# A change to a kernel

A Trainium2 kernel in raw Bass. Each change is traced through the code before it is run; then its result is given, and at the end why.

## The inputs

From the reference program:

~~~python
D_MODEL = 1024
BATCH = 1
SEQ = 512
DEPTH = 2
N_MIXERS = 3
N_A = len(range(0, DEPTH, N_MIXERS))
N_B = len(range(1, DEPTH, N_MIXERS))
N_C = len(range(2, DEPTH, N_MIXERS))
N_SUBLAYERS = 3
N_MOD = 3
CONV_WIDTH = 31
N_HEADS = 16
HEAD_DIM = D_MODEL // N_HEADS
Q_BLOCK = 128
POOL_WINDOWS = (2, 4, 8, 16)
POOL_GROUPS = len(POOL_WINDOWS)
POOL_GROUP_DIM = D_MODEL // POOL_GROUPS
D_FF = ((8 * D_MODEL // 3 + 127) // 128) * 128
EPS = 1e-6
kernel_name = "hybrid_conv_stickbreak_pool_macaron"
_drawn_inputs = setup_inputs
def setup_inputs(seed: int = 0) -> dict:
    key = jax.random.key(seed)
    ks = jax.random.split(key, 26)
    n = lambda k, shape, s: jax.random.normal(k, shape, jnp.float32) * s
    D, F, G = D_MODEL, D_FF, POOL_GROUP_DIM
    return {
        "x": n(ks[0], (BATCH, SEQ, D), 1.0),
        "c": n(ks[1], (BATCH, D), 1.0),
        "cond_w": n(ks[2], (D, D), D ** -0.5),
        "cond_b": n(ks[3], (D,), 0.02),
        "ada_w": n(ks[4], (DEPTH, D, N_SUBLAYERS * N_MOD * D), 0.1 * D ** -0.5),
        "ada_b": n(ks[5], (DEPTH, N_SUBLAYERS * N_MOD * D), 0.02),
        "norm_g": 1.0 + n(ks[6], (DEPTH, N_SUBLAYERS, D), 0.02),
        "ffn_w1": n(ks[7], (DEPTH, 2, D, F), D ** -0.5),
        "ffn_w3": n(ks[8], (DEPTH, 2, D, F), D ** -0.5),
        "ffn_w2": n(ks[9], (DEPTH, 2, F, D), F ** -0.5),
        "a_w_in": n(ks[10], (N_A, D, 2 * D), D ** -0.5),
        "a_b_in": n(ks[11], (N_A, 2 * D), 0.02),
        "a_dw": n(ks[12], (N_A, CONV_WIDTH, D), CONV_WIDTH ** -0.5),
        "a_dw_b": n(ks[13], (N_A, D), 0.02),
        "a_ln_g": 1.0 + n(ks[14], (N_A, D), 0.02),
        "a_ln_b": n(ks[15], (N_A, D), 0.02),
        "a_w_out": n(ks[16], (N_A, D, D), D ** -0.5),
        "a_b_out": n(ks[17], (N_A, D), 0.02),
        "b_w_qkv": n(ks[18], (N_B, D, 3 * D), D ** -0.5),
        "b_q_g": 1.0 + n(ks[19], (N_B, HEAD_DIM), 0.02),
        "b_k_g": 1.0 + n(ks[20], (N_B, HEAD_DIM), 0.02),
        "b_w_o": n(ks[21], (N_B, D, D), D ** -0.5),
        "p_w": n(ks[22], (N_C, POOL_GROUPS, G, G), G ** -0.5),
        "p_b": n(ks[23], (N_C, POOL_GROUPS, G), 0.02),
        "p_scale": 1.0 + n(ks[24], (N_C, D), 0.1),
    }
def setup_inputs(seed=0):
    import zlib
    import numpy as np
    out = dict(_drawn_inputs(seed))
    spreads = {}
    factors = {'cond_b': 8.0,
     'a_b_in': 4.394,
     'a_ln_g': 4.194,
     'a_ln_b': 4.71,
     'a_b_out': 2.816,
     'b_q_g': 8.0,
     'b_k_g': 22.63}
    for name, (base, spread) in spreads.items():
        noise = np.random.default_rng([zlib.crc32(name.encode()), seed]).standard_normal(out[name].shape)
        drawn = base * np.exp(spread * noise) if base else spread * noise
        out[name] = __import__('jax').numpy.asarray(drawn.astype(out[name].dtype))
    for name, factor in factors.items():
        out[name] = (out[name] * factor).astype(out[name].dtype)
    return out
~~~

## The kernel

This version passes the check below. Parts that the changes do not touch are left out, as marked.

~~~python
from contextlib import ExitStack
import numpy as np
import concourse.bass as bass
from concourse import mybir
F32 = mybir.dt.float32
F32R = mybir.dt.float32r
U32 = mybir.dt.uint32
ALU = mybir.AluOpType
ACT = mybir.ActivationFunctionType
P = 128
S = 512
D = 1024
F = 2816
KD = D // P
KF = F // P
HF = KF // 2
W = 31
PB = [5] * 6 + [6] * 2
TV = [W - 4 * b for b in PB]
PB_AT = [4 * sum(PB[:c]) for c in range(KD)]
PBM = max(PB)
PIVOT = 4
LAG = 2
CENTRED = {6: (0, 1, 2, 3, 4), 7: (5,)}
HEADS = 16
HD = D // HEADS
EPS = 1e-6
EXP_LN_SET = 6
NEG = -1.0e30
SIGNLESS = 0x7FFFFFFF
SLAB = KD * 2 * P
DOWN = HF * P
GW = 512
NFFN = 4
PIECE = [slice(512, 1280), slice(0, 512)]
QL = S + (S - P) + P + (S - 2 * P)
N_UP = [0, 50, 88, 142]
N_DOWN = [n + KF for n in N_UP]
N_CONV = N_DOWN[0] + 2 * KD
N_OUT = N_CONV + KD
N_QKV = N_DOWN[2] + 2 * KD
N_WO = N_QKV + 12
assert N_UP[1] == N_OUT + 4 and N_UP[2] == N_DOWN[1] + 2 * KD and N_UP[3] == N_WO + 4
VEC = {}
# ... lines 45 to 49 left out
NVEC = _at
START = [0, 1, 4, 5, 2, 3]
START_AT = [(0, 1), (2, 3), (4, 5), (6, 7), (8, 9), (0, 1)]
START_USE = [1, 1, 1, 1, 1, 2]
STEP0 = 1
Q_FFN = [6, 20, 31]
Q_BODIES = [11, 11, 7, 0]
Q_DOWN = 17
ENTRY = {0: 0, 1: 1, 3: 2, 4: 3, 5: 4, 6: 5}
FIRST = {0: N_UP[0], 1: N_CONV, 3: N_UP[1], 4: N_UP[2], 5: N_QKV, 6: N_UP[3]}
FFN_ENTRY = [0, 3, 4, 6]
FFN_TURN = [ENTRY[m] for m in FFN_ENTRY]
MODS = {0: (0, 0), 1: (0, 1), 3: (0, 2), 4: (1, 0), 5: (1, 1), 6: (1, 2)}
def trunk(nc, x_in, up_in, down_in, mix_in, ada_in, vec_in, dw_in, dwb_in, con_in, ind_in, sel_in, out):
    ctx = ExitStack()
    with ctx:
        def sb(name, shape, dt=F32):
            return ctx.enter_context(nc.sbuf_tensor(name, shape, dt))
        def sem(name):
            return ctx.enter_context(nc.semaphore(name))
        x = sb("x", [P, KD, S])
        with nc.sbuf_tensor("stk0", [P, 6, S], F32R) as stk0:
            pass
        act_tmp = sb("act_tmp", [P, 2, S])
        with nc.sbuf_tensor("sq_tmp", [P, 2, S], F32) as sq_tmp:
            pass
        parts = sb("parts", [P, 2, S], F32R)
        ss = sb("ss", [P, S])
        ada_acc = sb("ada_acc", [P, GW])
        fac_hi, fac_lo = parts[:, 0, :], parts[:, 1, :]
        ident = sb("ident", [P, P])
        ones = sb("ones", [P, P])
        ones_r = sb("ones_r", [P, P], F32R)
        st_r = sb("st_r", [P, 4], F32R)
# ... lines 84 to 91 left out
        st = sb("st", [P, 32])
        eps_col = st[:, 22:23]
# ... lines 94 to 98 left out
        with ExitStack() as scope:
            def ov(name, shape, dt=F32):
                return scope.enter_context(nc.sbuf_tensor(name, shape, dt))
# ... lines 102 to 140 left out
            ov("pad_f", [P, 2 * (KF - KD) * S - 2 * S])
            up_tmp = [ov(f"up_tmp{i}", [P, S])[:, :] for i in range(2)]
        with ExitStack() as scope:
            ov("pad_d", [P, 3 * SLAB])
            sel = ov("sel", [P, KD, P], F32R)
            y = ov("y", [P, 4, S])
            y_hi = ov("y_hi", [P, S], F32R)
            y_lo = ov("y_lo", [P, S], F32R)
            sel_f = ov("sel_f", [P, KD, P])
            con_f = ov("con_f", [P, 4, P])
            ind = ov("ind", [P, KD, 32])
            sq_qk = ov("sq_qk", [P, 2, S])
        stk = [stk0, stk1]
        K_HI, K_LO, Q_HI, Q_LO = range(4)
        ps = ctx.enter_context(nc.psum_tensor("ps", [P, 8, S], F32))
        pair = [[ps[:, 0, :], ps[:, 1, :]], [ps[:, 2, :], ps[:, 3, :]]]
        down_ps = [ps[:, 4, :], ps[:, 5, :]]
        row = ps[:, 6, :]
        ada_ps = ps[:, 7, 0:8]
        ada_rows = ps[:, 7, 0:P].rearrange("p (n r) -> p n r", n=4)
        ada_t = ps[:, 7, P:2 * P]
        mean_row = ps[:, 7, :]
        pivot_row = ps[:, 6, :]
        ln_sq, ln_sum = ps[:, 4, 0:4], ps[:, 0, 0:4]
        pivot_ps = ps[:, 7, 0:4]
        pivot_col, off_sq = st[:, 24:28], st[:, 28:32]
        zps = ps[:, :, :].rearrange("p b s -> p (b s)")
        x_in_s = [sem(f"x_in{i}") for i in range(2)]
        vec_s = sem("vec_in")
        stage_s = [sem(f"stage_in{i}") for i in range(10)]
        raw_s = [sem("raw0_in"), sem("raw1_in")]
        ada_s = sem("ada_in")
        dw_s = sem("dw_in")
        con_s = sem("con_in")
        out_s = sem("out_written")
        ones_done = sem("ones_done")
        hi_done = sem("hi_done")
        lo_done = sem("lo_done")
        slab_done = sem("slab_done")
        half_done = sem("half_done")
        ada_step = sem("ada_step")
        ada_col = sem("ada_col")
        ada_sum = sem("ada_sum")
        mod_done = sem("mod_done")
        e_done = sem("e_done")
        sq_done = sem("sq_done")
        ss_step = sem("ss_step")
        pivot_done = sem("pivot_done")
        pivot_kept = sem("pivot_kept")
        cen_done = sem("cen_done")
        lnsum_done = sem("lnsum_done")
        off_step = sem("off_step")
        stat_done = sem("stat_done")
        vec_step = sem("vec_step")
        sqrt_done = sem("sqrt_done")
        fac_step = sem("fac_step")
        facr_step = sem("facr_step")
        gs_done = sem("gs_done")
        gate_done = sem("gate_done")
        rdiag_done = sem("rdiag_done")
        row_done = sem("row_done")
        t_done = sem("t_done")
        hhi_done = sem("hhi_done")
        hsum_done = sem("hsum_done")
        ehi_done = sem("ehi_done")
        elo_done = sem("elo_done")
        e_used = sem("e_used")
        shift_step = sem("shift_step")
        bias_sum = sem("bias_sum")
        bias_done = sem("bias_done")
        fac_kept = sem("fac_kept")
        u0_done = sem("u0_done")
# ... lines 213 to 263 left out
        def vcol(name, i, n=1):
            return vec[:, VEC[name] + i:VEC[name] + i + n]
        def mod(layer, sub, which, i=0, n=KD):
            at = ((layer * 3 + sub) * 3 + which) * KD + i
            return mods[:, at:at + n]
        def f32(ap):
            return ap.bitcast(F32)
        def z_of(t, p):
            base = 3 * S * (t % 2)
            return zps[:, base + PIECE[p].start:base + PIECE[p].stop]
        def spread_bank(b):
            return down_ps[b % 2] if b < KD or b >= 14 else ps[:, 6 + b % 2, :]
        def restack(queue, c, groups):
            queue.wait_ge(u_done, c + 1)
            if c >= 3:
                queue.wait_ge(tapp_done, c - 2)
            n = S + PB[c] - 1
            for g in groups:
                for j in range(4):
                    at = TV[c] + PB[c] * j
                    queue.dma_start(u_blk[32 * j:32 * j + 32, c % 3, g, 0:n],
                                    u[32 * g:32 * g + 32, c % 2, at:at + n]).then_inc(ublk_s[c % 2], 16)
        def h_parts(m):
            return 4 * m + (4 if m > 2 else 0)
        def h_odd_parts(m):
            return 4 * m - (4 if m > 2 else 0)
        def ss_steps(m):
            return 6 * m + (m > 1) + max(0, m - 3)
        def entry(m):
            return (e_hi, e_lo) if m in (3, 6) else (h_hi, h_lo)
        shift_acc = act_tmp[:, 1, 0:2 * P]
        bias_ps = ps[:, 7, 16:18]
        c_wide, e_wide = (ada_acc[:, 32 * KD * i:32 * KD * (i + 1)].rearrange("p (k r) -> p k r", r=32) for i in range(2))
        def wide(ap):
            return ap.rearrange("p (k r) -> p k r", r=1).broadcast_to((P, KD, 32))
        def bias_steps(m):
            return ENTRY[m] + 1 + (2 if m else 0)
        def qk_square(c):
            return (sq_tmp if c % 4 >= 2 else sq_qk)[:, c % 2, :]
        def t_buf(c):
            return (sq_tmp if c % 4 >= 2 else act_tmp)[:, c % 2, :]
        @block.sync
        def _(sp):
            def load(n, src, cols=SLAB):
                if n >= 2:
                    sp.wait_ge(lo_done, n - 1)
                sp.dma_start(raw[n % 2][:, 0:cols], src).then_inc(raw_s[n % 2], 16)
            def load_ada(a):
                sp.wait_ge(ada_step, 4 * a + (STEP0 - 48))
                sp.dma_start(ada_raw[:, :, :].rearrange("p k n -> p (k n)"), ada_in[a, :, :]).then_inc(ada_s, 16)
            def up_loads(j, i, ada):
                for s in range(2):
                    sp.wait_ge(lo_done, N_UP[j] + 2 * i + s + 1)
                    sp.dma_start(raw[s][:, :], up_in[KF * j + 2 * i + 2 + s, :, :]).then_inc(raw_s[s], 16)
                    if ada:
                        load_ada(2 * (Q_FFN[j] + i) + s)
# ... lines 320 to 339 left out
            sp.dma_start(vec[:, :], vec_in).then_inc(vec_s, 16)
            sp.dma_start(ident[:, :], con_in[:, 0, :]).then_inc(vec_s, 16)
            def load_group(n):
                for s in range(2):
                    b, a = START_AT[n][s], 2 * START[n] + s
                    if START_USE[n] == 2:
                        sp.wait_ge(ada_sum, 1)
                    sp.dma_start(stage[b][:, :, :].rearrange("p k n -> p (k n)"), ada_in[a, :, :]).then_inc(stage_s[b], 16)
# ... lines 348 to 416 left out
        def _(pool):
            pool.memset(eps_col, EPS).then_inc(ones_done, 1)
            pool.memset(ones[:, :], 1.0).then_inc(ones_done, 1)
            def squares(m, c):
                if c == 0:
                    return
                pool.wait_ge(sq_done, KD * m + c + 1)
                if c > 1:
                    pool.wait_ge(ss_step, ss_steps(m) + c - 1)
                a = sq_tmp[:, 0, :] if c == 1 else ss[:, :]
                pool.tensor_tensor(ss[:, :], a, sq_tmp[:, c % 2, :], ALU.add).then_inc(ss_step, 1)
            def h_odds(m):
                for c in range(1, KD, 2):
                    pool.wait_ge(hhi_done, KD * m + c + 1)
                    pool.tensor_tensor(h_lo[:, c, :], t_buf(c), f32(h_hi[:, c, :]), ALU.subtract) \
                        .then_inc(h_odd_done, 1)
# ... lines 433 to 436 left out
            def v_add(c):
                pool.wait_ge(v_done, c + 1)
                if c > 1:
                    pool.wait_ge(vsum_step, c - 1)
                if c == PIVOT:
                    pool.wait_ge(pivot_done, 1)
                a = v[:, 0, :] if c == 1 else v_sum[:, :]
                pool.tensor_tensor(v_sum[:, :], a, v[:, c, :], ALU.add).then_inc(vsum_step, 1)
            pool.wait_ge(eye_done, 4)
            pool.wait_ge(dw_s, 32)
            def tap_matrices(c):
                if c >= 2:
                    pool.wait_ge(tapp_done, c - 1)
                n = 4 * PB[c]
                pool.tensor_tensor(
                    taps_w[:, c % 2, 0:n * 32].rearrange("p (t m) -> p t m", t=n),
                    eye_blk[:, :].rearrange("p (t m) -> p t m", t=1).broadcast_to((P, n, 32)),
                    dw_blk[:, PB_AT[c]:PB_AT[c] + n].rearrange("p (t m) -> p t m", m=1).broadcast_to((P, n, 32)),
                    ALU.mult).then_inc(tapw_done, 1)
            def distance_add(c):
                pool.wait_ge(sq_done, KD * 2 + c + 1)
                if c > 1:
                    pool.wait_ge(ss_step, ss_steps(2) + c - 1)
                a = prod[:, 0, :] if c == 1 else ss[:, :]
                pool.tensor_tensor(ss[:, :], a, prod[:, c, :], ALU.add).then_inc(ss_step, 1)
            tap_matrices(0)
            for c in range(KD):
# ... lines 464 to 478 left out
            def split_low(c):
                for k in range(2):
                    pool.wait_ge(qkhi_done, 2 * c + k + 1)
                    pool.tensor_tensor(parted[:, (K_LO, Q_LO)[k], :], qk[:, (KD + c, c)[k], :],
                                       f32(parted[:, (K_HI, Q_HI)[k], :]), ALU.subtract).then_inc(qklo_done, 1)
# ... lines 484 to 489 left out
        def _(act):
            def hi(n, cols=SLAB):
                act.wait_ge(raw_s[n % 2], 16 * (n // 2 + 1))
                if n >= 2:
                    act.wait_ge(slab_done, n - 1)
                act.activation(wsp[n % 2][:, 0, 0:cols], raw[n % 2][:, 0:cols], ACT.Copy).then_inc(hi_done, 1)
            def square(m, c, src, ready, value):
                act.wait_ge(ready, value)
                if c >= 2:
                    act.wait_ge(ss_step, ss_steps(m) + max(1, c - 2))
                act.activation(sq_tmp[:, c % 2, :], src, ACT.Square).then_inc(sq_done, 1)
            def table():
                act.wait_ge(ones_done, 2)
                act.activation(st[:, 20:21], ones[:, 0:1], ACT.Sqrt)
            def root(m):
                if m == 2:
                    act.wait_ge(vec_step, 4 * m + 1)
                    act.activation(st[:, 4:8], st[:, 0:4], ACT.Sqrt).then_inc(sqrt_done, 1)
                    return
                act.wait_ge(stat_done, m + 1)
                act.activation(st[:, 4:8], row[:, 0:4], ACT.Sqrt, bias=eps_col, scale=1.0 / D) \
                    .then_inc(sqrt_done, 1)
            def entry_high(m, c):
                if c == 0:
                    act.wait_ge(gs_done, (m if m < 2 else m - 1) + 1)
                act.activation(entry(m)[0][:, c, :], x[:, c, :], ACT.Copy, scale=gs[:, c:c + 1]).then_inc(ehi_done, 1)
            def h_his(m, layer, sub):
                for c in range(KD):
                    act.wait_ge(t_done, KD * m + c + 1)
                    if entry(m)[0] is h_hi:
                        if c < KD - 1:
                            act.wait_ge(e_used, (KD - 1) * ENTRY[m] + c + 1)
                        else:
                            act.wait_ge(slab_done, FIRST[m] + 1)
                    shift = mod(layer, sub, 0, c, 1)
                    if c % 2:
                        act.activation(t_buf(c), t_buf(c), ACT.Identity, bias=shift).then_inc(hsum_done, 1)
                        act.wait_ge(hsum_done, h_odd_parts(m) + c // 2 + 1)
                        act.activation(h_hi[:, c, :], t_buf(c), ACT.Copy).then_inc(hhi_done, 1)
                    else:
                        act.activation(h_hi[:, c, :], t_buf(c), ACT.Identity, bias=shift).then_inc(hhi_done, 1)
                    if c == 3:
                        hi(FIRST[m] + 2)
            def up_step(j, i, s, split=True, first=None, turn=None):
                n = N_UP[j] + 2 * i + s
                tmp = act_tmp[:, s, :]
                if first is not None:
                    tmp = up_tmp[0]
                    act.wait_ge(u0_done, 2 * ENTRY[first] + 1)
                    act.wait_ge(bias_done, bias_steps(first))
                    act.activation(tmp, tmp, ACT.Silu, bias=b0[:, 0:1]).then_inc(silu_done, 1)
                else:
                    act.wait_ge(slab_done, n + 1)
# ... lines 543 to 596 left out
            def distance(c):
                act.wait_ge(cen_done, c + 1)
                act.activation(prod[:, c, :], prod[:, c, :], ACT.Square).then_inc(sq_done, 1)
            for c in range(KD):
                if c == 0:
                    act.wait_ge(u0_done, 2 * ENTRY[1] + 1)
                    act.wait_ge(bias_done, bias_steps(1))
                    act.activation(prod[:, 0, :], prod[:, 0, :], ACT.Sigmoid, bias=b0[:, 1:2]).then_inc(sig_done, 1)
                else:
                    act.wait_ge(slab_done, N_CONV + c + 1)
# ... lines 607 to 615 left out
                act.wait_ge(u_done, c + 1)
                act.activation(v_odd[:, :], u[:, c % 2, 1:1 + S], ACT.Copy, scale=dw[:, c, 1:2]).then_inc(tap_one, 1)
                restack(act, c, (2, 3))
                for b in CENTRED.get(c, ()):
# ... lines 620 to 624 left out
            for c in range(KD):
                act.wait_ge(t_done, KD * 2 + c + 1)
                act.activation(t_buf(c), t_buf(c), ACT.Silu, scale=vcol("ln_g", c),
                               bias=vcol("ln_b", c)).then_inc(yact_done, 1)
                act.wait_ge(yact_done, c + 1)
                act.activation(h_hi[:, c, :], t_buf(c), ACT.Copy).then_inc(hhi_done, 1)
            def out_steps(n0, m, nxt):
                for i in range(4):
                    if i < 2:
                        hi(n0 + i + 2)
                    elif i == 2:
                        hi(nxt)
                    for d in (2 * i, 2 * i + 1):
                        square(m, d, x[:, d, :], x_done, KD * (m - 2) + d + 1)
                        entry_high(m, d)
                hi(nxt + 1)
# ... lines 641 to 650 left out
            def y_root(g):
                act.wait_ge(yv_done, g + 1)
                act.activation(y[:, 1, :], y[:, 0, :], ACT.Sqrt).then_inc(ysq_done, 1)
            for s in range(12):
                if 0 < s < 11:
# ... lines 656 to 672 left out
            def o_high(c):
                act.wait_ge(av_done, c + 1)
                act.activation(h_hi[:, c, :], ps[:, 6 + c % 2, :], ACT.Copy).then_inc(ohi_done, 1)
            def weights(t, p):
                act.wait_ge(cum_done, 2 * t + p + 1)
                if t >= 4 and p == 0:
                    act.wait_ge(av_done, t // 2 - 1)
                act.activation(a_f[:, t % 4, PIECE[p]], z_of(t, p), ACT.Exp).then_inc(a_done, 1)
            act.add_instruction(mybir.InstLoadActFuncSet(
                name=nc.get_next_instruction_name(), engine=mybir.EngineType.Activation, act_func_set_id=EXP_LN_SET))
            for t in range(HEADS):
                if t == 0:
                    act.wait_ge(bc_done, 2 * KD)
                for p in range(2):
# ... lines 687 to 693 left out
                    else:
                        act.wait_ge(abs_done, t + 1)
                    act.activation(w, w, ACT.Exp, scale=-1.0).then_inc(ln_step, 1)
                    act.wait_ge(ln_step, 5 * t + 2 * p + 2)
                    act.activation(w, w, ACT.Ln, bias=ones[:, 0:1]).then_inc(ln_step, 1)
                    if t >= 1:
                        weights(t - 1, p)
# ... lines 701 to 712 left out
        def _(dve):
            def lo(n, cols=SLAB):
                dve.wait_ge(hi_done, n + 1)
                dve.tensor_tensor(wsp[n % 2][:, 1, 0:cols], raw[n % 2][:, 0:cols], f32(wsp[n % 2][:, 0, 0:cols]), ALU.subtract) \
                    .then_inc(lo_done, 1)
            def ada_half(q, s, buf, acc):
                for k in range(4):
                    a = 8 * q + (STEP0 - 48) + 4 * s + k
                    w = e_col[:, 4 * s + k:4 * s + k + 1]
                    if s == 0 and k == 0:
                        dve.tensor_scalar(acc, buf[:, k, :], w, None, ALU.mult).then_inc(ada_step, 1)
                    else:
                        dve.wait_ge(ada_step, a)
                        dve.scalar_tensor_tensor(out=acc, in0=buf[:, k, :], scalar=w, in1=acc, op0=ALU.mult,
                                                 op1=ALU.add).then_inc(ada_step, 1)
            def ada_take(q, n=None):
                n = q if n is None else n
                dve.wait_ge(ada_sum, n + 1)
                if isinstance(q, int) and q < 2:
                    dst, b = e_pre[:, 4 * q:4 * q + 4], vcol("cond_b", 4 * q, 4)
                else:
                    dst = mods[:, :].rearrange("p (g n) -> p g n", n=4)[:, q - 2, :]
                    b = vcol("ada_b", 0, 144).rearrange("p (g n) -> p g n", n=4)[:, q - 2, :]
                dve.transpose(ada_t, ps[:, 7, 0:P]).then_inc(ada_col, 1)
                dve.wait_ge(ada_col, n + 1)
                dve.tensor_tensor(dst, ada_t.rearrange("p (n r) -> p n r", n=4)[:, :, 0], b, ALU.add).then_inc(mod_done, 1)
            def start_take(n):
                ada_take(START[n], n)
            def centre(c):
                dve.scalar_tensor_tensor(out=v[:, c, :], in0=mean_row, scalar=-1.0 / D, in1=v[:, c, :], op0=ALU.mult,
                                         op1=ALU.add).then_inc(vc_done, 1)
            def factor(m):
                vv, sd, y0, y1 = st[:, 0:4], st[:, 4:8], st[:, 8:12], st[:, 16:20]
                if m == 2:
                    dve.wait_ge(stat_done, m + 1)
                    dve.wait_ge(off_step, 3)
                    dve.scalar_tensor_tensor(out=vv, in0=ln_sq, scalar=1.0 / D, in1=off_sq, op0=ALU.mult,
                                             op1=ALU.subtract).then_inc(vec_step, 1)
                    centre(2)
                    dve.wait_ge(sqrt_done, m + 1)
                else:
                    dve.wait_ge(sqrt_done, m + 1)
                    dve.tensor_scalar(vv, row[:, 0:4], 1.0 / D, EPS, ALU.mult, ALU.add).then_inc(vec_step, 1)
                dve.reciprocal(y0, sd).then_inc(vec_step, 1)
                dve.wait_ge(vec_step, 4 * m + 2)
                dve.tensor_tensor(y1, y0, y0, ALU.mult).then_inc(vec_step, 1)
                dve.wait_ge(vec_step, 4 * m + 3)
                dve.scalar_tensor_tensor(out=y1, in0=y1, scalar=-0.5, in1=vv, op0=ALU.mult, op1=ALU.mult) \
                    .then_inc(vec_step, 1)
                dve.wait_ge(vec_step, 4 * m + 4)
                dve.scalar_tensor_tensor(out=sd, in0=y1, scalar=1.5, in1=y0, op0=ALU.add, op1=ALU.mult) \
                    .then_inc(fac_step, 1)
                dve.wait_ge(fac_step, m + 1)
                dve.tensor_copy(st_r[:, :], sd).then_inc(facr_step, 1)
                for part in range(2):
                    if part == 1:
                        dve.tensor_tensor(y0, sd, f32(st_r[:, :]), ALU.subtract).then_inc(facr_step, 1)
                    dve.wait_ge(facr_step, 2 * m + part + 1)
                    dve.tensor_tensor(
                        (fac_hi, fac_lo)[part].rearrange("p (c m) -> p c m", c=4),
                        ident[:, :].rearrange("p (c m) -> p c m", c=1).broadcast_to((P, 4, P)),
                        (f32(st_r[:, :]), y0)[part].rearrange("p (c m) -> p c m", m=1).broadcast_to((P, 4, P)),
                        ALU.mult).then_inc(rdiag_done, 1)
            def gains(m, layer, sub):
                dve.wait_ge(mod_done, 2 + 18 * layer + 6 * sub + 4 if m else 4)
                dve.scalar_tensor_tensor(out=gs[:, :], in0=mod(layer, sub, 1), scalar=1.0,
                                         in1=vcol("norm_g", (3 * layer + sub) * KD, KD), op0=ALU.add,
                                         op1=ALU.mult).then_inc(gs_done, 1)
            def entry_low(m, c):
                dve.wait_ge(ehi_done, KD * ENTRY[m] + c + 1)
                e = entry(m)
                dve.scalar_tensor_tensor(out=e[1][:, c, :], in0=x[:, c, :], scalar=gs[:, c:c + 1],
                                         in1=f32(e[0][:, c, :]), op0=ALU.mult, op1=ALU.subtract).then_inc(elo_done, 1)
            def shift_sums(m):
                n = FIRST[m]
                if m:
                    dve.wait_ge(raw_s[0], 16 * (n // 2 + 1))
# ... lines 790 to 792 left out
                for k in range(KD):
                    src, w = slab[:, 2 * k * P:2 * (k + 1) * P], mod(*MODS[m], 0, k, 1)
                    if k == 0:
                        dve.tensor_scalar(shift_acc, src, w, None, ALU.mult).then_inc(shift_step, 1)
                    else:
                        dve.wait_ge(shift_step, KD * ENTRY[m] + k)
                        dve.scalar_tensor_tensor(out=shift_acc, in0=src, scalar=w, in1=shift_acc, op0=ALU.mult,
                                                 op1=ALU.add).then_inc(shift_step, 1)
            def keep_bias(m):
                dve.wait_ge(bias_sum, ENTRY[m] + 1)
                if m == 1:
                    for b in range(2):
                        dve.tensor_tensor(b0[:, b:b + 1], bias_ps[:, b:b + 1], vcol("b_in", KD * b), ALU.add) \
                            .then_inc(bias_done, 1)
                    dve.drain().then_inc(bias_done, 1)
                else:
                    dve.tensor_copy(b0[:, :], bias_ps).then_inc(bias_done, 1)
            def first_factor(m, dst, src):
                if src is pair[0][0] or src is pair[0][1]:
                    dve.wait_ge(slab_done, FIRST[m] + 1)
                dve.wait_ge(fac_kept, ENTRY[m] + 1)
                return dve.tensor_tensor(dst, src, ss[:, :], ALU.mult)
            def h_lows(m, layer, sub):
# ... lines 816 to 823 left out
                for c in range(0, KD, 2):
# ... lines 825 to 829 left out
                    for b in (c, c + 1):
# ... lines 831 to 834 left out
                        dve.scalar_tensor_tensor(out=t_buf(b), in0=x[:, b, :], scalar=gs[:, b:b + 1],
                                                 in1=row, op0=ALU.mult, op1=ALU.mult).then_inc(t_done, 1)
                    if c == 4:
                        dve.tensor_copy(ss[:, :], row).then_inc(fac_kept, 1)
                    dve.wait_ge(hhi_done, KD * m + c + 1)
                    dve.scalar_tensor_tensor(out=h_lo[:, c, :], in0=t_buf(c), scalar=mod(layer, sub, 0, c, 1),
# ... lines 841 to 846 left out
            def gate(layer, sub, k, factor_):
                dve.wait_ge(mod_done, 2 + 18 * layer + 6 * sub + 6)
                dve.tensor_scalar(gt[:, :], mod(layer, sub, 2), 1.0, factor_, ALU.add, ALU.mult).then_inc(gate_done, 1)
                dve.wait_ge(gate_done, k)
            def x_add(d, src):
                dve.scalar_tensor_tensor(out=x[:, d, :], in0=src, scalar=gt[:, d:d + 1], in1=x[:, d, :],
                                         op0=ALU.mult, op1=ALU.add).then_inc(x_done, 1)
            def up_step(j, i, s, ada, split=True, take=True, first=None, turn=None, between=None):
                n = N_UP[j] + 2 * i + s
                f = KF * j + 2 * i + (s if turn is None else turn)
                tmp = act_tmp[:, s, :]
                if first is not None:
                    tmp = up_tmp[0]
                    for b in range(2 if first else 0):
                        first_factor(first, up_tmp[b], pair[0][b]).then_inc(u0_done, 1)
                    if first:
                        lo(n + 2)
                    dve.wait_ge(silu_done, f + 1)
                    dve.wait_ge(u0_done, 2 * ENTRY[first] + 2)
                    dve.scalar_tensor_tensor(out=tmp, in0=up_tmp[1], scalar=b0[:, 1:2], in1=tmp, op0=ALU.add,
                                             op1=ALU.mult).then_inc(g_full, 1)
# ... lines 868 to 890 left out
                    def first_half(s):
                        dve.wait_ge(ada_s, 16 * (2 * Q_FFN[0] - 11 + s))
                        ada_half(Q_FFN[0], s, ada_raw, ada_acc[:, :])
# ... lines 894 to 941 left out
            dve.wait_ge(ones_done, 2)
            dve.tensor_copy(ones_r[:, :], ones[:, :]).then_inc(ones_done, 1)
            dve.wait_ge(vec_s, 32)
            dve.tensor_copy(c_wide, wide(vcol("c", 0, KD))).then_inc(ada_step, 1)
# ... lines 946 to 948 left out
            def square_add(c):
                dve.wait_ge(sq_done, c + 1)
                if c > 1:
                    dve.wait_ge(ss_step, c - 1)
                a = sq_tmp[:, 0, :] if c == 1 else ss[:, :]
                dve.tensor_tensor(ss[:, :], a, sq_tmp[:, c % 2, :], ALU.add).then_inc(ss_step, 1)
            for c in range(1, 4):
                square_add(c)
# ... lines 957 to 968 left out
            def tap_steps(c, t):
                return sum(TV[:c]) - c + t - 1
            def taps(c, lo_t, hi_t):
                for t in range(lo_t, hi_t):
# ... lines 973 to 975 left out
                    if t == 0:
                        dve.tensor_scalar(dst, src, w, vcol("dw_b", c), ALU.mult, ALU.add).then_inc(tap_step, 1)
                    elif t >= 2:
                        if t == 3:
# ... lines 980 to 984 left out
            def combine(c):
                dve.wait_ge(tapp_done, c + 1)
                dve.wait_ge(vodd_done, c + 1)
                dve.tensor_tensor(v[:, c, :], v[:, c, :], down_ps[c % 2], ALU.add).then_inc(v_done, 1)
            def from_pivot(c):
                dve.wait_ge(pivot_done, 1)
                dve.wait_ge(v_done, c + 1)
                dve.scalar_tensor_tensor(out=prod[:, c, :], in0=pivot_row, scalar=-1.0 / (PIVOT * P), in1=v[:, c, :],
                                         op0=ALU.mult, op1=ALU.add).then_inc(cen_done, 1)
# ... lines 994 to 996 left out
            for j in range(4):
                b = slice(32 * j, 32 * j + 32)
                dve.tensor_copy(eye_blk[b, :], ident[b, b]).then_inc(eye_done, 1)
            for b in range(2):
                last = dve.memset(u[:, b, 0:W - 1], 0.0)
# ... lines 1002 to 1047 left out
            dve.wait_ge(off_step, 2)
            dve.tensor_scalar(off_sq, off_sq, EPS, None, ALU.subtract).then_inc(off_step, 1)
            factor(2)
            centre(3)
            centre(4)
            dve.wait_ge(row_done, 3)
            for c in range(KD + 1):
                if c < KD:
                    if c >= 4:
                        dve.wait_ge(h_done, h_parts(2) + c - 3)
                    dve.wait_ge(vc_done, c + 1)
                    dve.tensor_tensor(t_buf(c), v[:, c, :], row, ALU.mult).then_inc(t_done, 1)
                if c + 5 < KD:
                    centre(c + 5)
# ... lines 1062 to 1093 left out
            def head_factors(g):
                dve.wait_ge(ind_done, 2 * (g + 1))
                dve.tensor_scalar(y[:, 0, :], ps[:, 6 + g, :], 1.0 / HD, EPS, ALU.mult, ALU.add).then_inc(yv_done, 1)
                dve.wait_ge(ysq_done, g + 1)
                dve.reciprocal(y[:, 2, :], y[:, 1, :]).then_inc(yn_step, 1)
# ... lines 1099 to 1112 left out
            def normalise(b):
                dve.wait_ge(bc_done, b + 1)
                dve.scalar_tensor_tensor(out=qk[:, b, :], in0=qk[:, b, :], scalar=vcol("qk_g", 1) if b >= KD else q_gain,
                                         in1=spread_bank(b), op0=ALU.mult, op1=ALU.mult).then_inc(qkn_done, 1)
            def split_qk(c):
                dve.wait_ge(qkn_done, KD + c + 1 if c < 2 else 2 * KD)
                if c >= 1:
                    dve.wait_ge(stk_s[(c - 1) % 2], 128 * ((c - 1) // 2 + 1))
                dve.tensor_copy(parted[:, K_HI, :], qk[:, KD + c, :]).then_inc(qkhi_done, 1)
                dve.tensor_copy(parted[:, Q_HI, :], qk[:, c, :]).then_inc(qkhi_done, 1)
# ... lines 1123 to 1153 left out
            def magnitude(t):
                dve.wait_ge(z_done, 2 * t + 2)
                dve.tensor_scalar(sp_abs[:, t % 2, PIECE[1]].bitcast(U32), z_of(t, 1).bitcast(U32), SIGNLESS, None,
                                  ALU.bitwise_and).then_inc(abs_done, 1)
            def softplus(t, p):
                w = sp_abs[:, t % 2, PIECE[p]]
                dve.wait_ge(ln_step, 5 * t + 2 * p + 3)
                dve.scalar_tensor_tensor(out=w, in0=z_of(t, p), scalar=0.0, in1=w, op0=ALU.max, op1=ALU.add) \
                    .then_inc(sp_done, 1)
                dve.wait_ge(sp_done, 2 * t + p + 1)
                if t >= 1:
                    dve.wait_ge(cum_done, 2 * t)
                dve.tensor_copy(sp_hi[:, PIECE[p]], w).then_inc(sphi_done, 1)
                dve.wait_ge(sphi_done, 2 * t + p + 1)
                dve.tensor_tensor(sp_lo[:, PIECE[p]], w, f32(sp_hi[:, PIECE[p]]), ALU.subtract).then_inc(splo_done, 1)
            def o_low(c):
                dve.wait_ge(ohi_done, c + 1)
                dve.tensor_tensor(h_lo[:, c, :], ps[:, 6 + c % 2, :], f32(h_hi[:, c, :]), ALU.subtract) \
                    .then_inc(o_done, 1)
# ... lines 1173 to 1204 left out
        def _(pe):
            def triple(dst, a_hi_, a_lo_, b_hi_, b_lo_, start, stop):
                pe.matmul(dst, a_hi_, b_hi_, start=start, stop=False, skip_group_check=True)
                pe.matmul(dst, a_hi_, b_lo_, start=False, stop=False, skip_group_check=True)
                return pe.matmul(dst, a_lo_, b_hi_, start=False, stop=stop, skip_group_check=True)
# ... lines 1210 to 1249 left out
            def first_slab(m):
# ... lines 1251 to 1254 left out
                for k in range(KD):
                    if k == (3 if m else 5):
                        sums(m)
                    if k == 6 and m == 0:
                        start_group(4)
                    if k == (5 if m else 7):
# ... lines 1261 to 1272 left out
            def bias_sums(m):
                pe.wait_ge(shift_step, KD * (ENTRY[m] + 1))
                if m in (1, 4):
                    pe.wait_ge(mod_done, (Q_DOWN + 2 if m == 1 else Q_FFN[1] + 10) + 1)
                for b in range(2):
                    last = pe.matmul(bias_ps[:, b:b + 1], shift_acc[:, b * P:(b + 1) * P], ones[:, 0:1], start=True,
                                     stop=True, skip_group_check=True)
                last.then_inc(bias_sum, 1)
            def two_chunks_in_turn(slot, banks):
                w = wsp[slot]
                for b in range(2):
                    for k in range(KD):
                        at = slice((2 * k + b) * P, (2 * k + b + 1) * P)
                        last = triple(banks[b], w[:, 0, at], w[:, 1, at], h_hi[:, k, :], h_lo[:, k, :],
                                      k == 0, k == KD - 1)
                    last.then_inc((half_done, slab_done)[b], 1)
            def stats(m):
                sums(m)
                spread(m)
            def sums(m):
                def add(src, first, stop, sem_):
                    for c in range(4):
                        last = pe.matmul(row[:, c:c + 1], src[:, c * P:(c + 1) * P], ones[:, 0:1],
                                         start=(first and c == 0), stop=stop, skip_group_check=True)
                    if sem_ is not None:
                        last.then_inc(sem_, 1)
                if m:
                    pe.wait_ge(ss_step, ss_steps(m) + 7)
                    add(ss, True, True, stat_done)
                    return
                pe.wait_ge(ss_step, ss_steps(m) + 6)
                add(ss, True, False, None)
                pe.wait_ge(sq_done, KD * m + KD)
                add(sq_tmp[:, 1, :], False, True, stat_done)
            def spread(m):
                pe.wait_ge(rdiag_done, 2 * m + 1)
                pe.matmul(row, ones_r[:, :], fac_hi, start=True, stop=False)
                pe.wait_ge(rdiag_done, 2 * m + 2)
                pe.matmul(row, ones_r[:, :], fac_lo, start=False, stop=True).then_inc(row_done, 1)
            def ada_reduce(q):
                pe.wait_ge(ada_step, 8 * q + (STEP0 - 40))
                for b in range(4):
                    last = pe.matmul(ada_rows[32 * b:32 * b + 32, :, :], ones[:, 0:32],
                                     ada_acc[:, :].rearrange("p (n b r) -> p n b r", n=4, b=4)[:, :, b, :],
                                     start=True, stop=True, skip_group_check=True)
                last.then_inc(ada_sum, 1)
            def start_group(n):
# ... lines 1320 to 1335 left out
            def up_step(j, i, s, m, ada, at_k=2):
                pe.wait_ge(lo_done, N_UP[j] + 2 * i + s + 1)
                reduce_ = (lambda: ada_reduce(Q_FFN[j] + i - 1)) if ada and s == 1 else None
                two_chunks(s, pair[s], m, reduce_, at_k).then_inc(slab_done, 1)
# ... lines 1340 to 1382 left out
            def conv_in(c):
                if c == 2:
                    third_slab(N_CONV + 2, pair[0], u0_done, 2 * ENTRY[1] + 2)
                    return
                pe.wait_ge(lo_done, N_CONV + c + 1)
                if c > 2:
                    pe.wait_ge(u_done, c - 1)
                if c == 0:
                    first_slab(1).then_inc(slab_done, 1)
                    return
                two_chunks(c % 2, pair[c % 2], 1 if c == 1 else None, pivot if c == PIVOT + LAG else None, 6) \
                    .then_inc(slab_done, 1)
            def token_sums(dst, src, start, stop):
                for b in range(4):
                    last = pe.matmul(dst[:, b:b + 1], src[:, b * P:(b + 1) * P], ones[:, 0:1],
                                     start=(start and b == 0), stop=stop, skip_group_check=True)
                return last
            def pivot():
                pe.wait_ge(vsum_step, PIVOT - 1)
                pe.matmul(pivot_row, ones[:, :], v_sum[:, :], start=True, stop=True)
                token_sums(pivot_ps, v_sum, True, True).then_inc(pivot_done, 1)
            def conv_taps(c):
                pe.wait_ge(tapw_done, c + 1)
                pe.wait_ge(ublk_s[c % 2], 256 * (c // 2 + 1))
                if c >= 2:
                    pe.wait_ge(v_done, c - 1)
                for t in range(PB[c]):
                    for g in range(4):
                        at = (g * PB[c] + t) * 32
                        last = pe.matmul(ps[32 * g:32 * g + 32, 4 + c % 2, :], taps_w[:, c % 2, at:at + 32],
                                         u_blk[:, c % 3, g, t:t + S], start=(t == 0), stop=(t == PB[c] - 1),
                                         skip_group_check=True)
                last.then_inc(tapp_done, 1)
# ... lines 1416 to 1424 left out
            pe.wait_ge(v_done, KD)
            pe.matmul(mean_row, ones[:, :], v[:, KD - 1, :], start=False, stop=True).then_inc(mean_done, 1)
            token_sums(ln_sum, v_sum, True, False)
            token_sums(ln_sum, v[:, KD - 1, :], False, True).then_inc(lnsum_done, 1)
            pe.wait_ge(ss_step, ss_steps(2) + 6)
            token_sums(ln_sq, ss, True, False)
            pe.wait_ge(sq_done, KD * 2 + KD)
            token_sums(ln_sq, prod[:, KD - 1, :], False, True).then_inc(stat_done, 1)
            spread(2)
            for i in range(4):
# ... lines 1435 to 1443 left out
            def head_sums(g):
                pe.wait_ge(con_s, 48)
                pe.wait_ge(qksq_done, 4 * g + 4)
                for j in range(4):
                    last = pe.matmul(ps[32 * j:32 * j + 32, 6 + g // 2, :], ind[:, (4 * g + j) % KD, :],
                                     qk_square(j), start=(g % 2 == 0), stop=(g % 2 == 1), skip_group_check=True)
                last.then_inc(ind_done, 1)
            def head_spread(b):
                pe.wait_ge(y_done, 2 * (b // KD) + 2)
                if 2 <= b < 14:
                    pe.wait_ge(qkn_done, b - 1)
                w = sel[:, b % KD, :]
                pe.matmul(spread_bank(b), w, y_hi[:, :], start=True, stop=False)
                pe.matmul(spread_bank(b), w, y_lo[:, :], start=False, stop=True).then_inc(bc_done, 1)
# ... lines 1458 to 1487 left out
            def span(base, c, q0):
                return slice(base + at_key[c] + q0 - P * c, base + at_key[c] + S - P * c)
# ... lines 1490 to 1513 left out
            def suffix(t, p):
                base = 3 * S * (t % 2)
                blocks = ((1, 2, 3), (0,))[p]
                for part in (sp_hi, sp_lo):
                    pe.wait_ge(sphi_done if part is sp_hi else splo_done, 2 * t + p + 1)
                    for c in blocks:
                        for later in range(c, 4):
                            last = pe.matmul(zps[:, span(base, c, P * later)],
                                             con[:, 2 if later == c else 3, :],
                                             part[:, span(0, later, P * later)],
                                             start=False, stop=(part is sp_lo), skip_group_check=True)
                last.then_inc(cum_done, 1)
            def values(c2):
                pe.wait_ge(a_done, 4 * c2 + 4)
                if c2 >= 2:
                    pe.wait_ge(o_done, c2 - 1)
                for c in range(4):
                    for half in range(2):
                        cols = slice(P * c2 + HD * half, P * c2 + HD * (half + 1))
                        last = pe.matmul(ps[HD * half:HD * half + HD, 6 + c2 % 2, P * c:S], v_f[:, c, cols],
                                         a_f[:, (2 * c2 + half) % 4, span(0, c, P * c)], start=(c == 0), stop=(c == 3),
                                         skip_group_check=True)
                last.then_inc(av_done, 1)
            def keep_clock(n):
                pe.wait_ge(qkn_done, 2 * KD - 2)
                for _ in range(n):
                    pe.matmul(ps[:, 7, :], con[:, 0, :], con[:, :, :].rearrange("p c n -> p (c n)"), start=True,
                              stop=True, skip_group_check=True)
# ... lines 1542 to 1571 left out
def kernel(**inputs):
# ... lines 1573 to 1575 left out
    def cols(v):
        return np.ascontiguousarray(v.reshape(-1, P).T)
    def slabs(w, rows, width):
        w = w.reshape(-1, w.shape[-2] // (rows * P), rows, P, w.shape[-1] // width, width)
        return w.transpose(0, 4, 1, 3, 2, 5).reshape(-1, P, rows * width)
# ... lines 1581 to 1607 left out
    for name, v in (("x_t", x_t), ("up", up), ("down", down), ("mix", mix), ("ada", ada), ("vec", vec), ("dw", dw), ("dw_blk", dw_blk),
# ... lines 1609 to 1611 left out
        args.append(nc.dram_tensor(name + "_d", v.shape, F32, kind="ExternalInput").ap())
    out = nc.dram_tensor("out_t", (P, KD, S), F32, kind="ExternalOutput").ap()
# ... lines 1614 to 1618 left out
~~~

## The check

Each version is built for the chip and then run in the instruction-level simulator with its race detector on. The run must end, and the outputs must be finite and agree with the reference within bounds. A version can fail by a data race, a semaphore race, a deadlock, NaN or inf, wrong values, a read of memory that it has not written, or a refusal by the build. The simulator fills memory that was never written with NaN and refuses most reads of bytes that still belong to an earlier tile.

## Change 1, to the kernel above

~~~diff
--- before.py
+++ after.py
@@ -156,6 +156,8 @@
         pair = [[ps[:, 0, :], ps[:, 1, :]], [ps[:, 2, :], ps[:, 3, :]]]
         down_ps = [ps[:, 4, :], ps[:, 5, :]]
         row = ps[:, 6, :]
+        row_t = ps[:, 6, P:2 * P]
+        row_cols = row_t.rearrange("p (c r) -> p c r", c=4)[:, :, 0]
         ada_ps = ps[:, 7, 0:8]
         ada_rows = ps[:, 7, 0:P].rearrange("p (n r) -> p n r", n=4)
         ada_t = ps[:, 7, P:2 * P]
@@ -191,6 +193,7 @@
         lnsum_done = sem("lnsum_done")
         off_step = sem("off_step")
         stat_done = sem("stat_done")
+        stat_col = sem("stat_col")
         vec_step = sem("vec_step")
         sqrt_done = sem("sqrt_done")
         fac_step = sem("fac_step")
@@ -289,6 +292,8 @@
             return 4 * m - (4 if m > 2 else 0)
         def ss_steps(m):
             return 6 * m + (m > 1) + max(0, m - 3)
+        def stat_cols(m):
+            return m + 1 - (m > 2)
         def entry(m):
             return (e_hi, e_lo) if m in (3, 6) else (h_hi, h_lo)
         shift_acc = act_tmp[:, 1, 0:2 * P]
@@ -506,8 +511,8 @@
                     act.wait_ge(vec_step, 4 * m + 1)
                     act.activation(st[:, 4:8], st[:, 0:4], ACT.Sqrt).then_inc(sqrt_done, 1)
                     return
-                act.wait_ge(stat_done, m + 1)
-                act.activation(st[:, 4:8], row[:, 0:4], ACT.Sqrt, bias=eps_col, scale=1.0 / D) \
+                act.wait_ge(stat_col, stat_cols(m))
+                act.activation(st[:, 4:8], row_cols, ACT.Sqrt, bias=eps_col, scale=1.0 / D) \
                     .then_inc(sqrt_done, 1)
             def entry_high(m, c):
                 if c == 0:
@@ -751,8 +756,11 @@
                     centre(2)
                     dve.wait_ge(sqrt_done, m + 1)
                 else:
+                    dve.wait_ge(stat_done, m + 1)
+                    dve.transpose(row_t, ps[:, 6, 0:P]).then_inc(stat_col, 1)
+                    dve.wait_ge(stat_col, stat_cols(m))
+                    dve.tensor_scalar(vv, row_cols, 1.0 / D, EPS, ALU.mult, ALU.add).then_inc(vec_step, 1)
                     dve.wait_ge(sqrt_done, m + 1)
-                    dve.tensor_scalar(vv, row[:, 0:4], 1.0 / D, EPS, ALU.mult, ALU.add).then_inc(vec_step, 1)
                 dve.reciprocal(y0, sd).then_inc(vec_step, 1)
                 dve.wait_ge(vec_step, 4 * m + 2)
                 dve.tensor_tensor(y1, y0, y0, ALU.mult).then_inc(vec_step, 1)
@@ -768,6 +776,13 @@
                     if part == 1:
                         dve.tensor_tensor(y0, sd, f32(st_r[:, :]), ALU.subtract).then_inc(facr_step, 1)
                     dve.wait_ge(facr_step, 2 * m + part + 1)
+                    if m != 2:
+                        dve.tensor_tensor(
+                            (fac_hi, fac_lo)[part].rearrange("p (b c i) -> p b c i", b=4, c=4),
+                            ident[:, :].rearrange("p (b c i) -> p b c i", b=4, c=1).broadcast_to((P, 4, 4, 32)),
+                            (f32(st_r[:, :]), y0)[part].rearrange("p (b c i) -> p b c i", b=1, i=1).broadcast_to((P, 4, 4, 32)),
+                            ALU.mult).then_inc(rdiag_done, 1)
+                        continue
                     dve.tensor_tensor(
                         (fac_hi, fac_lo)[part].rearrange("p (c m) -> p c m", c=4),
                         ident[:, :].rearrange("p (c m) -> p c m", c=1).broadcast_to((P, 4, P)),
@@ -1291,9 +1306,9 @@
                 spread(m)
             def sums(m):
                 def add(src, first, stop, sem_):
-                    for c in range(4):
-                        last = pe.matmul(row[:, c:c + 1], src[:, c * P:(c + 1) * P], ones[:, 0:1],
-                                         start=(first and c == 0), stop=stop, skip_group_check=True)
+                    for b in range(4):
+                        last = pe.matmul(ps[32 * b:32 * b + 32, 6, 0:P], ones[:, 0:32], src[:, b * P:(b + 1) * P],
+                                         start=first, stop=stop, skip_group_check=True)
                     if sem_ is not None:
                         last.then_inc(sem_, 1)
                 if m:
~~~

### Trace

1. The diff, hunk by hunk.
 - Names `row_t` (bank 6, columns 128:256) and `row_cols` (every 32nd column of it, shape [128, 4]).
 - A semaphore `stat_col`, and the function `stat_cols(m)`.
 - ACT `root(m)`, m≠2: waits on `stat_col` and reads `row_cols` in place of `row[:, 0:4]`.
 - DVE `factor(m)`, m≠2: waits `stat_done`, transposes bank 6 columns 0:128 into `row_t`, waits `stat_col`, reads `row_cols` into `vv`, then waits `sqrt_done`. The read of the sums moves from after that wait to before it.
 - DVE diagonal build, m≠2: a four-dimensional (b c i) form into `fac_hi`/`fac_lo`.
 - PE `sums.add`: four matmuls into bank 6, partitions 32b:32b+32, columns 0:128, with `ones[:, 0:32]` stationary and `start=first` on each.

2. Layout of the sums. With lhsT `ones[:, 0:32]` and rhs `src[:, b*P:(b+1)*P]`, the output [32b+r, j] is the sum over partitions of src[:, 128b+j], the same for every r. For b=0 this holds tokens 0..127 on partitions 0..31; for b=3, tokens 384..511 on partitions 96..127. The VectorE transpose works on independent 32×32 blocks, so `row_t`[32b+i, 32c+r] = in[32b+r, 32c+i], which is token 128b+32c+i. `row_cols`[32b+i, c] takes r=0, so partition 37, column 2 holds token 128+64+5=197. All 128×128 source elements have been written by the four quadrants, so nothing unwritten is transposed.

3. Does the diagonal build undo that layout? `fac[p, 128b+32c+i] = ident[p, 32b+i] * st[p, c]`. `spread` sums over p with ones, giving st[32b+i, c] at column 128b+32c+i. Column 197 is b=1, c=2, i=5 and takes st[37, 2], the token of step 2. The shapes agree: fac gives [128,4,4,32], ident [128,4,1,32] broadcast, st [128,1,4,1] broadcast. Each has three free dimensions, within the three 3-D patterns of the tensor-tensor form. Token order is restored.

4. m=2 keeps the old path: `ln_sq` is filled by `token_sums` as [i, c], and the old `(c m)` diagonal is kept because `continue` applies only when m≠2. The two layouts never mix.

5. Accumulation bits. For m=0, `add(ss, True, False, None)` has start on all four matmuls, then `add(sq_tmp[:, 1, :], False, True, stat_done)` has none. The old code started only c==0 because all four columns shared the same quadrants. Now each matmul owns its own quadrant, and a start clears the bank on the quadrants written, so each quadrant is opened once and the second pass adds. Correct. `spread` later opens the bank anew.

6. Semaphore values. `stat_cols`: m=0→1, 1→2, 3→3, 4→4, 5→5, 6→6, one increment per m≠2, from the transpose alone. `stat_done` still counts m=2, so m+1 stands there. `vec_step`: `vv` gives 4m+1 and the reciprocal 4m+2, both on DVE in the same order as before; the waits 4m+2..4m+4 still fit.

7. Can the waits cycle? ACT now waits for DVE to reach the transpose, and DVE waits for PE's `stat_done`, then for ACT's `sqrt_done`. Inside `factor` this is a chain: PE, DVE, ACT, DVE. Whether DVE needs something that ACT issues after `root` before reaching `factor` depends on `h_lows` and the callers, which are left out; no printed line makes a cycle.

8. Is each operand legal? Matmul output of 32 partitions at 32b has the twin `ada_rows[32 * b:32 * b + 32, :, :]`. A VectorE transpose from bank columns 0:128 to 128:256 of the same bank has the twin in `ada_take`, also followed by a completion wait before the read. Writes are 4-byte fp32 and there is one PSUM input per instruction. Legal.

9. Can PE's `spread` overwrite `row_cols` while ACT or DVE still reads it? PE waits `rdiag_done` 2m+1. DVE increments it after `wait_ge(sqrt_done, m + 1)` and after `vv` has been consumed through the `vec_step` waits. ACT's read ended before `sqrt_done`. That pair is ordered.

10. ACT's and DVE's reads of bank 6. Before the change DVE ran `dve.wait_ge(sqrt_done, m + 1)` and then `dve.tensor_scalar(vv, row[:, 0:4], ...)`, so ACT's read of bank 6 had completed before DVE's began. What orders them now? ACT: `act.wait_ge(stat_col, stat_cols(m))`, then `act.activation(st[:, 4:8], row_cols, ACT.Sqrt, ...)`. DVE: `dve.wait_ge(stat_col, stat_cols(m))`, then `dve.tensor_scalar(vv, row_cols, ...)`. For m=0 both wait for the value 1, which the one transpose raises, and both then read columns 128, 160, 192, 224 of bank 6 on all 128 partitions. The `sqrt_done` wait now comes after DVE's read, and ACT has no wait on `vec_step` for m≠2. Nothing orders the two.

11. Is read against read harmless? In SBUF it would be. In PSUM the Trainium skill's PSUM page states that two different engines on one bank and 32-partition quadrant at once raise a collision, and it names a ScalarE read with a VectorE read among the pairs measured; colliding readers mostly get wrong data. The two reads are released by the same increment, so overlap is the expected schedule, for m=0, 1, 3, 4, 5 and 6.

12. How does the neighbouring code treat this hazard? `o_low` waits `ohi_done` before reading the bank that `o_high` reads. `magnitude` takes `z_of(t, 1)`, which lies in the first bank of its set, while piece 0 starts at column 512, the next bank. The printed readers of a shared bank are serialised or split by bank, so the removed ordering carried weight.

13. Other new accesses. The wider write of bank 6 columns 0:128 follows `ss_step`, hence the previous squares, and the earlier readers of the bank already had to finish. `st[:, 4:8]` is rewritten by ACT after the transpose, behind the previous factor's DVE reads. The added semaphore is one more of the 256 on the core, of which some are reserved.

14. Weighing. The arithmetic, bits, counts and operand forms hold. The one fault found is the pair of unordered reads of bank 6 by ScalarE and VectorE after `stat_col`, first met at m=0. It does not change the data in a model that ignores read-read conflicts, so a pass remains possible if the detector counts only pairs that include a write. On the stated bank rule, the forecast is that the run is refused for a PSUM bank conflict.

Verdict before the run: it fails with a data race (chance of passing: 36 in 100).

### Result

The version failed with a data race.

~~~text
PsumBankConflict: PSUM bank conflict (core 0): Activation READ(ps) and the earlier DVE READ(ps) both use PSUM bank 6, partitions 0-31, and nothing orders them: the earlier instruction is DVE instruction #28 and engine Activation is only synchronized with DVE instructions through #27.
Prior Instruction I-2484 : DVE TensorScalarPtr wait:S[stat_col]>=1 out=[dt.float32@st_set:[[32, 128], [1, 4]]] in=[dt.float32@ps_set+3200:[[4096, 128], [32, 4]], 0.0009765625, 0.000001] op0=AluOpType.mult reverse0=False op1=AluOpType.add reverse1=False apply_transpose=False is_tensor_scalar_addr=False is_scalar_tensor_tensor=False is_tensor_tensor_scan=False negate_second_output=False  update:S[vec_step]++1
Current Instruction I-1003 : ACT Activation wait:S[stat_col]>=1 out=[dt.float32@st_set+4:[[32, 128], [1, 4]]] in=[dt.float32@ps_set+3200:[[4096, 128], [32, 4]], dt.float32@st_set+22:[[32, 128], [1, 1]], 0.0009765625, 0] func=ActivationFunctionType.Sqrt  update:S[sqrt_done]++1
~~~

## Trying a fix

Step 10 found this fault. The message's S[stat_col]>=1 releases both Activation I-1003 and DVE I-2484, instruction #28, onto bank 6, partitions 0-31; Activation is synchronized only through #27. Restoring `sqrt_done` before the `vv` read orders them for every m≠2.

~~~diff
--- before.py
+++ after.py
@@ -760,6 +760,6 @@
                     dve.transpose(row_t, ps[:, 6, 0:P]).then_inc(stat_col, 1)
                     dve.wait_ge(stat_col, stat_cols(m))
+                    dve.wait_ge(sqrt_done, m + 1)
                     dve.tensor_scalar(vv, row_cols, 1.0 / D, EPS, ALU.mult, ALU.add).then_inc(vec_step, 1)
-                    dve.wait_ge(sqrt_done, m + 1)
                 dve.reciprocal(y0, sd).then_inc(vec_step, 1)
                 dve.wait_ge(vec_step, 4 * m + 2)
~~~

ACT's read of `row_cols` completes before `sqrt_done`, and DVE reads only after that wait. ACT needs just `stat_col` from the transpose, already issued by DVE, so the move adds no cycle. No semaphore count changes, and `spread` still follows both reads through `rdiag_done`. The remaining risk is a second fault behind the first one, in a left-out user of bank 6 or in a later layout; the printed lines show none. Chance of passing: 88 in 100.

The patched version passed the check.

The pass confirms that ordering the two reads closes the reported conflict, and no second fault showed; the patched version was not run on a chip. The patch cures the fault: VectorE's read now waits for ScalarE's. It gives up the overlap of those two reads, the one line order of the change it takes back; the transpose and the new layout stay. The one edit serves each m≠2, and the printed code shows no second place to mend.

## Why change 1 failed

The message refuses two engines that use one bank and quadrant with nothing to order them, two reads included. The Trainium skill's PSUM page gives the hazard behind it: on the chip the two may not access one bank and quadrant at the same time. Before the change, `dve.wait_ge(sqrt_done, m + 1)` stood between the two reads of `row[:, 0:4]`.

A chip would be harmed if the reads overlap: the skill measures `PSUM_COLLISION` for ScalarE-read with VectorE-read, with colliding readers mostly getting wrong data. This kernel on a chip: not run.

The trace in hindsight. The forecast was right. Step 10 decided it, and step 11 added that reads against reads count.

Step 14's doubt, "if the detector counts only pairs that include a write", is settled: the message reports READ against READ. Step 11's "overlap is the expected schedule" was a guess about timing; the message needs only that nothing orders the pair. Step 7 rested partly on left-out callers, and step 13's "earlier readers of the bank already had to finish" quoted no line. The patched version's pass, with the same layout and counts, found no fault in steps 2 to 9. It keeps `row_t` in bank 6, so it also tried step 8's transpose within one PSUM bank.

To carry over. When a wait is moved past a PSUM read, or two engines are released by one semaphore to read the same result, check that something orders their accesses per bank and quadrant, reads included; SBUF has no such rule for reads by two engines.
